# A change to a kernel

A Trainium2 kernel in Tile for eight cores. Each change is traced through the code before it is run; then its result is given, and at the end why.

## The inputs

From the reference program:

~~~python
D_MODEL = 1024
BATCH = 1
SEQ = 512
DEPTH = 1
GRID_W = 64
CTX_LEN = 256
HEAD_DIM = 64
ROPE_THETA = 10000.0
NORM_EPS = 1e-6
Q_BLOCK = 128
DIFF_HEADS = 4
DIFF_V_DIM = 2 * HEAD_DIM
DIFF_WIDTH = DIFF_HEADS * DIFF_V_DIM
GQA_Q_HEADS = 8
GQA_KV_HEADS = 2
GQA_GROUP = GQA_Q_HEADS // GQA_KV_HEADS
GQA_WIDTH = GQA_Q_HEADS * HEAD_DIM
MIX_WIDTH = DIFF_WIDTH + GQA_WIDTH
GQA_KV_WIDTH = GQA_KV_HEADS * HEAD_DIM
IN_COLS = 3 * DIFF_WIDTH + GQA_WIDTH + 2 * GQA_KV_WIDTH
_IN_SPLITS = (DIFF_WIDTH, 2 * DIFF_WIDTH, 3 * DIFF_WIDTH,
              3 * DIFF_WIDTH + GQA_WIDTH, 3 * DIFF_WIDTH + GQA_WIDTH + GQA_KV_WIDTH)
PEER_HEADS = 8
PEER_N_KEYS = 128
PEER_N_EXPERTS = PEER_N_KEYS * PEER_N_KEYS
PEER_QUERY_DIM = 256
PEER_HALF = PEER_QUERY_DIM // 2
PEER_TOPK = 16
PEER_CHUNK = 128
kernel_name = "hymba_diffattn_gqa_peer_dit"
_drawn_inputs = setup_float32
def setup_float32(seed: int = 0) -> dict:
    key = jax.random.key(0)
    ks = jax.random.split(key, 24)
    D = D_MODEL
    nrm = lambda k, shape, s: jax.random.normal(k, shape, jnp.float32) * s
    return {
        "x": nrm(ks[0], (BATCH, SEQ, D), 1.0),
        "c": nrm(ks[1], (BATCH, D), 1.0),
        "ctx": nrm(ks[2], (BATCH, CTX_LEN, D), 1.0),
        "c_ctx": nrm(ks[3], (D,), 1.0),
        "w_mod": nrm(ks[4], (DEPTH, D, 6 * D), 0.5 * D ** -0.5),
        "b_mod": nrm(ks[5], (DEPTH, 6 * D), 0.01),
        "norm1_g": 1.0 + nrm(ks[6], (DEPTH, D), 0.02),
        "norm2_g": 1.0 + nrm(ks[7], (DEPTH, D), 0.02),
        "w_in": nrm(ks[8], (DEPTH, D, IN_COLS), D ** -0.5),
        "w_out": nrm(ks[9], (DEPTH, MIX_WIDTH, D), MIX_WIDTH ** -0.5),
        "diff_lq1": nrm(ks[10], (DEPTH, HEAD_DIM), 0.1),
        "diff_lk1": nrm(ks[11], (DEPTH, HEAD_DIM), 0.1),
        "diff_lq2": nrm(ks[12], (DEPTH, HEAD_DIM), 0.1),
        "diff_lk2": nrm(ks[13], (DEPTH, HEAD_DIM), 0.1),
        "diff_subln_g": 1.0 + nrm(ks[14], (DEPTH, DIFF_V_DIM), 0.02),
        "gqa_q_norm_g": 1.0 + nrm(ks[15], (DEPTH, HEAD_DIM), 0.02),
        "gqa_k_norm_g": 1.0 + nrm(ks[16], (DEPTH, HEAD_DIM), 0.02),
        "peer_wq": nrm(ks[17], (DEPTH, D, PEER_HEADS * PEER_QUERY_DIM), D ** -0.5),
        "peer_subkeys": nrm(ks[18], (DEPTH, PEER_HEADS, 2, PEER_N_KEYS, PEER_HALF), PEER_HALF ** -0.5),
        "peer_u": nrm(ks[19], (DEPTH, PEER_N_EXPERTS, D), D ** -0.5),
        "peer_v": nrm(ks[20], (DEPTH, PEER_N_EXPERTS, D), (PEER_HEADS * PEER_TOPK) ** -0.5),
        "final_norm_g": 1.0 + nrm(ks[21], (D,), 0.02),
    }
def setup_float32(seed=0):
    import zlib
    import numpy as np
    out = dict(_drawn_inputs(seed))
    spreads = {}
    factors = {'b_mod': 5.908,
     'norm1_g': 8.0,
     'norm2_g': 8.0,
     'diff_lq1': 8.0,
     'diff_lq2': 4.989,
     'diff_subln_g': 8.0,
     'gqa_q_norm_g': 8.0,
     'gqa_k_norm_g': 8.0,
     'peer_wq': 3.715,
     'peer_subkeys': 3.704,
     'peer_u': 4.157,
     'peer_v': 3.704,
     'final_norm_g': 2.743}
    for name, (base, spread) in spreads.items():
        noise = np.random.default_rng([zlib.crc32(name.encode()), seed]).standard_normal(out[name].shape)
        drawn = base * np.exp(spread * noise) if base else spread * noise
        out[name] = __import__('jax').numpy.asarray(drawn.astype(out[name].dtype))
    for name, factor in factors.items():
        out[name] = (out[name] * factor).astype(out[name].dtype)
    return out
def setup_inputs():
    return {k: jnp.asarray(v).astype(jnp.bfloat16) for k, v in setup_float32(0).items()}
~~~

## The kernel

This version passes the check below.

~~~python
import contextlib
import math
import ml_dtypes
import numpy as np
import concourse.bass as bass
from concourse import mybir
BF = mybir.dt.bfloat16
F16 = mybir.dt.float16
F32 = mybir.dt.float32
U32 = mybir.dt.uint32
I32 = mybir.dt.int32
AF = mybir.ActivationFunctionType
OP = mybir.AluOpType
AX = mybir.AxisListType
EPS = 1e-6
LIMIT = 171008
KEEP = ("x1T", "h2", "gfr", "qT", "wq")
def input_shard_spec():
    eight = ("core_a", "core_b", "hbm")
    return {
        "peer_wq": (None, None, eight),
        "peer_subkeys": (None, eight, None, None, None),
        "peer_u": (None, eight, None),
        "peer_v": (None, eight, None),
    }
def _rope_tables():
    half = 16
    freqs = 10000.0 ** (-np.arange(half, dtype=np.float32) / half)
    n = np.arange(512)
    rows, cols = n // 64, n % 64
    cos = np.zeros((512, 64), np.float32)
    sin = np.zeros((512, 64), np.float32)
    for axis, pos in enumerate((rows, cols)):
        ang = pos.astype(np.float32)[:, None] * freqs[None, :].astype(np.float32)
        c, s = np.cos(ang), np.sin(ang)
        cos[:, axis * 32 : axis * 32 + 16] = c
        cos[:, axis * 32 + 16 : axis * 32 + 32] = c
        sin[:, axis * 32 : axis * 32 + 16] = -s
        sin[:, axis * 32 + 16 : axis * 32 + 32] = s
    tab = np.stack([cos, sin], 0).reshape(2, 4, 128, 64)
    tab = np.stack([tab * 0.125, tab], 0)
    return np.ascontiguousarray(tab.transpose(3, 0, 1, 2, 4)).reshape(128, 1024).astype(np.float32)
def kernel(tc, ins, outs):
    nc = tc.nc
    V, S, P, T, SY = nc.vector, nc.scalar, nc.gpsimd, nc.tensor, nc.sync
    out = outs[0]
    rope_d = nc.inline_tensor(_rope_tables(), name="rope_tab")
    blk = np.kron(np.eye(16, dtype=np.float32), np.ones((8, 8), np.float32))
    rsel = np.zeros((128, 8, 128), np.float32)
    for p in range(128):
        for g in range(8):
            rsel[p, g, (p % 16) * 8 + g] = 1.0
    iota = np.tile(np.arange(128, dtype=np.float32), (128, 1))
    iota16 = np.tile(np.repeat(np.arange(16, dtype=np.float32), 16), (128, 1))
    eye = np.eye(128, dtype=np.float32)
    cst = np.concatenate([eye, blk], axis=1)
    cst_d = nc.inline_tensor(np.ascontiguousarray(cst), name="cst_tab")
    bcst = np.concatenate([eye, iota16, rsel.reshape(128, 1024), iota], axis=1).astype(ml_dtypes.bfloat16)
    bcst_d = nc.inline_tensor(np.ascontiguousarray(bcst), name="bcst_tab")
    with contextlib.ExitStack() as st:
        cp = st.enter_context(tc.sbuf_pool(name="cp", bufs=1))
        fx = st.enter_context(tc.sbuf_pool(name="fx", bufs=1))
        wk = st.enter_context(tc.sbuf_pool(name="wk", bufs=2))
        ps = st.enter_context(tc.psum_pool(name="ps", bufs=1))
        def bank(shape, dt, name, tag="b"):
            return ps.tile(shape, dt, name=name, tag=tag, bufs=2)
        def bank2(name):
            return ps.tile([128, 1024], F32, name=name, tag="s2", bufs=2)
        held, freed = [], []
        def big(shape, dt, name):
            size = -(-int(np.prod(shape[1:])) * mybir.dt.size(dt) // 32) * 32
            if size <= 600 or name in KEEP:
                return fx.tile(shape, dt, name=name)
            spots = {0, LIMIT - size} | {b for _, b, _ in held} | {a - size for a, _, _ in held if a >= size}
            spots |= {e for pair in freed for e in pair}
            best = None
            for lo in spots:
                hi = lo + size
                if hi > LIMIT or any(a < hi and lo < b for a, b, _ in held):
                    continue
                age = max([n + 1 for n, (a, b) in enumerate(freed) if a < hi and lo < b], default=0)
                key = (age, lo if size > 2100 else -lo, lo)
                if best is None or key < best:
                    best = key
            assert best is not None, (name, size, sorted(held))
            lo = best[2]
            held.append((lo, lo + size, name))
            return cp.tile(shape, dt, name=name, offset=lo)
        def done(*names):
            for n in names:
                for h in [x for x in held if x[2] == n]:
                    held.remove(h)
                    freed.append(h[:2])
        mod1 = big([128, 8, 4], F32, "mod1")
        mod2 = big([128, 8, 4], F32, "mod2")
        oR = big([128, 768], F16, "oR")
        hT = [big([128, 8, 256], F16, f"hT{i}") for i in range(2)]
        cr = [big([128, 3, 16], BF, f"cr{q}") for q in range(4)]
        Gr = [big([128, 8, 256], BF, f"Gr{q}") for q in range(4)]
        pr = [[big([128, 512], BF, f"pr{q}{h}") for h in range(2)] for q in range(4)]
        yr = [big([128, 1024], BF, f"yr{q}") for q in range(4)]
        shared = [mod1[:], mod2[:], oR[:], hT[0][:], hT[1][:]] + [t[:] for t in cr + Gr + sum(pr, []) + yr]
        cc = st.enter_context(tc.collective(replica_groups=[list(range(8))], shared_outs=shared, sems=25))
        sem = list(cc.sems)
        def send(dst, src, i, **kw):
            inc = cc.remote_dma_broadcast_einops(dst, src, remote_sem=sem[i], **kw)
            cc.wait_inc(sem[i], inc, acquire=[dst])
        ms = tc.manual_schedule()
        ms.__enter__()
        S.preload_act_table_set("natural_log_exp_and_others")
        pid = SY.partition_id()
        rows = big([81, 128], BF, "rows")
        S.dma_start(out=rows[0:8, :], in_=ins["c"][0].rearrange("(k p) -> k p", p=128))
        S.dma_start(out=rows[8:16, :], in_=ins["c_ctx"][:].rearrange("(k p) -> k p", p=128))
        bcst_t = big([128, 1536], BF, "bcst_t")
        S.dma_start(out=bcst_t[:, 0:128], in_=bcst_d[:, 0:128])
        wm1 = big([128, 8, 256], BF, "wm1")
        SY.dma_start(out=wm1[:], in_=ins["w_mod"][0].rearrange("(k p) n -> p k n", p=128)[:, :, bass.ds(pid * 256, 256)])
        xn = [big([128, 2, 1024], BF, f"xn{i}") for i in range(3)]
        P.dma_start(out=rows[16:64, :], in_=ins["b_mod"][0].rearrange("(k p) -> k p", p=128))
        P.dma_start(out=rows[64:72, :], in_=ins["norm1_g"][0].rearrange("(k p) -> k p", p=128))
        SY.dma_start(out=xn[0][:], in_=ins["ctx"][0].rearrange("(q p) d -> p q d", p=128))
        x_src = ins["x"][0].rearrange("(q p) d -> p q d", p=128)
        SY.dma_start(out=xn[1][:, 0, :], in_=x_src[:, 0, :])
        idb = bcst_t[:, 0:128]
        iofx = bcst_t[:, 128:384].rearrange("p (a k) -> p a k", a=16)
        rselb = bcst_t[:, 384:1408].rearrange("p (g f) -> p g f", g=8)
        ones = big([128, 128], BF, "ones")
        P.memset(ones[:], 1.0)
        epst = big([128, 1], F32, "epst")
        P.memset(epst[:], EPS)
        QL = big([128, 4, 2, 128], F16, "QL")
        P.memset(QL[:], 0.0)
        def rsqrt_mean(dst, src, n):
            S.activation(dst, src, AF.Ln, scale=1.0 / n, bias=epst[: dst.shape[0], :])
            S.activation(dst, dst, AF.Exp, scale=-0.5)
        rp = bank([128, 16], BF, "rp")
        T.transpose(rp[:], rows[0:16, :], idb[0:16, 0:16])
        cols = big([128, 81], F32, "cols")
        sg = big([128, 16], F32, "sg")
        V.tensor_scalar_max(sg[:], rp[:], -80.0)
        S.activation(sg[:], sg[:], AF.Exp, scale=-1.0)
        V.tensor_scalar_add(sg[:], sg[:], 1.0)
        V.reciprocal(sg[:], sg[:])
        V.tensor_mul(sg[:], sg[:], rp[:])
        CV = big([128, 8, 2, 2], F16, "CV")
        sgv = sg[:].rearrange("p (w k) -> p k w", w=2)
        V.tensor_copy(CV[:, :, 0, :], sgv)
        V.tensor_sub(CV[:, :, 1, :], sgv, CV[:, :, 0, :])
        mps = bank([128, 2, 2, 2], F32, "mps")
        for j in range(2):
            for k in range(8):
                T.matmul(mps[:, j, :, :], lhsT=wm1[:, k, j * 128 : (j + 1) * 128], rhs=CV[:, k, :, :], start=(k == 0), stop=(k == 7))
        mine1 = big([128, 4], F32, "mine1")
        V.tensor_reduce(mine1[:].rearrange("p (j w) -> p j w", j=2), mps[:].rearrange("p j h w -> p j w h"), axis=AX.X, op=OP.add)
        send(mod1[:], mine1[:], 0, repeat="R p f -> S p R f")
        done("wm1")
        wi = big([128, 8, 448], BF, "wi")
        w_in = ins["w_in"][0].rearrange("(k p) n -> p k n", p=128)
        V.tensor_copy(wi[:, 0, 0:1], mine1[:, 0:1])
        rope = big([128, 2, 2, 4, 64], F32, "rope")
        rope_src = rope_d[:, :].rearrange("p (g a q d) -> p g a q d", g=2, a=2, q=4)
        gqk = big([128, 2, 64], BF, "gqk")
        for lo, n, off in ((0, 64, pid * 64 + 512), (64, 64, (pid // 4) * 64 + 2048), (128, 64, pid * 64), (192, 64, pid * 64 + 1536),
                           (256, 128, (pid // 2) * 128 + 1024), (384, 64, (pid // 4) * 64 + 2176)):
            SY.dma_start(out=wi[:, :, lo : lo + n], in_=w_in[:, :, bass.ds(off, n)])
            if lo == 192:
                SY.dma_start(out=rope[:, 1], in_=rope_src[:, 1])
                SY.dma_start(out=gqk[:, 0, :], in_=ins["gqa_q_norm_g"][0].partition_broadcast(128))
                SY.dma_start(out=gqk[:, 1, :], in_=ins["gqa_k_norm_g"][0].partition_broadcast(128))
            if lo == 64:
                SY.dma_start(out=xn[1][:, 1, :], in_=x_src[:, 1, :])
                SY.dma_start(out=xn[2][:], in_=x_src[:, 2:4, :])
        idh = big([128, 128], F16, "idh")
        V.tensor_copy(idh[:], idb)
        SY.dma_start(out=rope[:, 0], in_=rope_src[:, 0])
        wm2 = big([128, 8, 512], BF, "wm2")
        for i in range(2):
            SY.dma_start(out=wm2[:, 4 * i : 4 * i + 4, :],
                         in_=ins["w_mod"][0].rearrange("(k p) n -> p k n", p=128)[:, 4 * i : 4 * i + 4, bass.ds(pid * 512 + 2048, 512)])
        SY.dma_start(out=rows[72:80, :], in_=ins["norm2_g"][0].rearrange("(k p) -> k p", p=128))
        SY.dma_start(out=rows[80:81, :], in_=ins["diff_subln_g"][:, :])
        lamv = big([128, 4, 64], BF, "lamv")
        for i, n in enumerate(("diff_lq1", "diff_lk1", "diff_lq2", "diff_lk2")):
            SY.dma_start(out=lamv[:, i, :], in_=ins[n][0].partition_broadcast(128))
        xo = big([64, 1024], BF, "xo")
        xrr = ins["x"][0].rearrange("(q r t) d -> q r t d", q=4, r=8)
        for q in range(4):
            SY.dma_start(out=xo[q * 16 : (q + 1) * 16, :], in_=xrr[q, bass.ds(pid, 1), :, :].rearrange("r t d -> (r t) d"))
        skn = big([128, 2, 128], BF, "skn")
        SY.dma_start(out=skn[:], in_=ins["peer_subkeys"][0, 0].rearrange("a n d -> n a d"))
        fgr = big([8, 128], BF, "fgr")
        SY.dma_start(out=fgr[:], in_=ins["final_norm_g"][:].rearrange("(k p) -> k p", p=128))
        wo = big([128, 8, 1024], BF, "wo")
        for i in range(4):
            SY.dma_start(out=wo[:, 2 * i : 2 * i + 2, :], in_=ins["w_out"][0].rearrange("(k p) n -> p k n", p=128)[:, 2 * i : 2 * i + 2, :])
        wq = big([128, 8, 256], BF, "wq")
        SY.dma_start(out=wq[:], in_=ins["peer_wq"][0].rearrange("(k p) n -> p k n", p=128))
        cst_t = big([128, 256], F32, "cst_t")
        SY.dma_start(out=cst_t[:], in_=cst_d[:, :])
        SY.dma_start(out=bcst_t[:, 128:1536], in_=bcst_d[:, 128:1536])
        idf = cst_t[:, 0:128]
        blk8 = cst_t[:, 128:256]
        xT = big([128, 8, 768], BF, "xT")
        ss = big([128, 6], F32, "ss")
        rs = big([128, 6], F32, "rs")
        def sq(q):
            junk = wk.tile([128, 1024], BF, name="junk", bufs=1)
            S.activation(junk[:], xn[q // 2][:, q % 2, :], AF.Square, accum_out=ss[:, q : q + 1])
        def xtrans(q):
            xp = bank([128, 8, 128], BF, "xp", tag="u")
            for k in range(8):
                T.transpose(xp[:, k, :], xn[q // 2][:, q % 2, k * 128 : (k + 1) * 128], idb)
            return xp
        def xcopy(q, xp, copy):
            copy(xT[:, :, q * 128 : (q + 1) * 128], xp[:])
        def gram(dst, q):
            for k in range(8):
                xq = xT[:, k, q * 128 : (q + 1) * 128]
                T.matmul(dst, lhsT=xq, rhs=xq, start=(k == 0), stop=(k == 7))
        def diag(q, src):
            junkd = wk.tile([128, 128], BF, name="junkd", bufs=1)
            V.scalar_tensor_tensor(junkd[:], src, 1.0, idb, op0=OP.mult, op1=OP.mult, accum_out=ss[:, q : q + 1])
        def ln_mean(dst, src):
            S.activation(dst, src, AF.Ln, scale=1.0 / 1024, bias=epst[:])
        xcopy(0, xtrans(0), V.tensor_copy)
        sq(0)
        sq(1)
        xcopy(1, xtrans(1), S.copy)
        rp2 = bank([128, 72], BF, "rp2")
        T.transpose(rp2[:], rows[0:72, :], idb[0:72, 0:72])
        V.tensor_copy(cols[:, 16:72], rp2[:, 16:72])
        bm = cols[:, 16:64]
        n1 = cols[:, 64:72]
        xp2 = xtrans(2)
        M1 = mod1[:].rearrange("p r f -> p (r f)").rearrange("p (c w) -> p c w", w=2)
        A = big([128, 8, 2], F32, "A")
        AH = big([128, 8, 2], F32, "AH")
        AL = big([128, 8, 2], F32, "AL")
        B = big([128, 8, 2], F32, "B")
        SH = big([128, 8, 2, 2], F16, "SH")
        bc2 = lambda t: t.unsqueeze(2).to_broadcast([128, 8, 2])
        V.tensor_add(A[:], M1[:, 8:16, :], bc2(bm[:, 8:16]))
        V.tensor_add(B[:], M1[:, 0:8, :], bc2(bm[:, 0:8]))
        V.scalar_tensor_tensor(A[:], A[:], 1.0, bc2(n1), op0=OP.add, op1=OP.mult)
        V.tensor_copy(SH[:, :, :, 0], B[:])
        V.tensor_scalar_mul(AL[:], A[:], 2097153.0)
        V.tensor_sub(SH[:, :, :, 1], B[:], SH[:, :, :, 0])
        V.tensor_sub(AH[:], AL[:], A[:])
        V.tensor_sub(AH[:], AL[:], AH[:])
        V.tensor_sub(AL[:], A[:], AH[:])
        FH = [big([128, 8, 128], F16, f"FH{i}") for i in range(3)]
        FL = [big([128, 8, 128], F16, f"FL{i}") for i in range(3)]
        FV = [big([128, 8, 192], F16, f"FV{i}") for i in range(2)]
        def fold_hi(i, c0, w, ks):
            for k in ks:
                V.tensor_scalar_mul(FH[i][:, k, :], wi[:, k, c0 : c0 + 128], AH[:, k, w : w + 1])
        def fold_act(i, c0, w, ks):
            for k in ks:
                S.activation(FL[i][:, k, :], wi[:, k, c0 : c0 + 128], AF.Copy, scale=AL[:, k, w : w + 1])
        def fold(i, c0, w):
            fold_hi(i, c0, w, range(8))
            for k in range(0, 8, 2):
                V.tensor_scalar_mul(FL[i][:, k, :], wi[:, k, c0 : c0 + 128], AL[:, k, w : w + 1])
            fold_act(i, c0, w, range(1, 8, 2))
        shp = bank([128, 4, 2, 2], F32, "shp")
        shs = big([128, 4, 2], F32, "shs")
        shx = big([128, 2, 4, 2], F16, "shx")
        shb_k = big([128, 2, 128], F32, "shb_k")
        shb_v = big([128, 512], F32, "shb_v")
        COL = (0, 128, 256, 320)
        def shift(b0, b1):
            for b in range(b0, b1):
                for k in range(8):
                    T.matmul(shp[:, b, :, :], lhsT=wi[:, k, COL[b] : COL[b] + 128], rhs=SH[:, k, :, :], start=(k == 0), stop=(k == 7))
        def shift_evac(b0, b1):
            V.tensor_reduce(shs[:, b0:b1, :], shp[:, b0:b1, :, :], axis=AX.X, op=OP.add)
            V.tensor_copy(shx[:, 0, b0:b1, :], shs[:, b0:b1, :])
            V.tensor_sub(shx[:, 1, b0:b1, :], shs[:, b0:b1, :], shx[:, 0, b0:b1, :])
        def spread(dst, parts):
            for w, b, o in parts:
                i0 = 64 if b == 3 else 0
                for a in range(2):
                    T.matmul(dst[:, o : o + 128 - i0], lhsT=shx[:, a, b, w : w + 1].to_broadcast([128, 128]), rhs=idh[:, i0:128], start=(a == 0), stop=(a == 1))
        fold(1, 0, 1)
        xcopy(2, xp2, S.copy)
        del xp2
        def keep_warm(n, rhs, lhsT):
            warm = bank([128, 512], F32, "warm", tag="s2")
            for _ in range(n):
                T.matmul(warm[:], lhsT=lhsT, rhs=rhs, start=True, stop=True)
        keep_warm(2, xn[0][:, 0, 0:512], idb)
        shift(0, 1)
        xp3 = xtrans(3)
        xcopy(3, xp3, V.tensor_copy)
        del xp3
        fold(0, 0, 0)
        CT = big([128, 2, 4, 2, 64], F32, "CT")
        ST = big([128, 2, 4, 2, 64], F32, "ST")
        gkf = big([128, 2, 2, 64], F32, "gkf")
        P.tensor_copy(gkf[:, 0, :, :], gqk[:])
        gv = gqk[:].rearrange("p g (a h i) -> p g a h i", a=2, h=2)
        gs = gkf[:, 1, :, :].rearrange("p g (a h i) -> p g a h i", a=2, h=2)
        for g in range(2):
            P.tensor_copy(gs[:, g, :, 0, :], gv[:, g, :, 1, :])
            P.tensor_copy(gs[:, g, :, 1, :], gv[:, g, :, 0, :])
        for g in (1, 0):
            P.tensor_copy(CT[:, g, :, 0, :], rope[:, g, 0, :, :])
            P.tensor_copy(ST[:, g, :, 0, :], rope[:, g, 1, :, :])
            P.tensor_mul(CT[:, g, :, 1, :], rope[:, g, 0, :, :], gkf[:, 0, g : g + 1, :].to_broadcast([128, 4, 64]))
            P.tensor_mul(ST[:, g, :, 1, :], rope[:, g, 1, :, :], gkf[:, 1, g : g + 1, :].to_broadcast([128, 4, 64]))
        def fold_v(w, k0, k1):
            P.tensor_mul(FV[w][:, k0:k1, :], wi[:, k0:k1, 256:448], A[:, k0:k1, w].unsqueeze(2).to_broadcast([128, k1 - k0, 192]))
        done("xn0", "xn1", "xn2", "rope")
        Y = big([128, 2, 4, 2, 64], F32, "Y")
        Yc = big([128, 2, 2, 64], F32, "Yc")
        VV = big([128, 6, 192], F16, "VV")
        ssg = big([128, 10], F32, "ssg")
        rsg = big([128, 10], F32, "rsg")
        Z = big([128, 2, 4, 2, 64], F32, "Z")
        t2 = big([128, 2, 4, 2, 64], F32, "t2")
        sqc = big([128, 2, 64], F32, "sqc")
        QH = big([128, 4, 2, 2, 64], F16, "QH")
        KN = big([128, 6, 2, 2, 64], F16, "KN")
        KT = [big([128, 768], F16, f"KT{hd}") for hd in range(2)]
        QHT = [big([128, 2, 512], F16, f"QT{hd}") for hd in range(2)]
        PK, PQ, PV = [None] * 2, [None] * 2, [None] * 3
        def project(dst, q, parts):
            for n_, W_ in enumerate(parts):
                for k in range(8):
                    T.matmul(dst, lhsT=xT[:, k, q * 128 : (q + 1) * 128], rhs=W_[:, k, :],
                             start=(n_ == 0 and k == 0), stop=(n_ == len(parts) - 1 and k == 7))
        fh = lambda t: t.rearrange("p h d -> p (h d)")
        def split_k(sl, Zk, E=V):
            S.copy(KN[:, sl, :, 0, :], Zk)
            E.tensor_sub(KN[:, sl, :, 1, :], Zk, KN[:, sl, :, 0, :])
        def trans_k(lo, n, copy):
            kp = bank([128, 2, n * 128], F16, "kp", tag="u")
            for hd in range(2):
                for j in range(n):
                    T.transpose(kp[:, hd, j * 128 : (j + 1) * 128], KN[:, lo + j, hd, :, :].rearrange("p a d -> p (a d)"), idh[:])
            for hd in range(2):
                (copy or (S.copy if hd else V.tensor_copy))(KT[hd][:, lo * 128 : (lo + n) * 128], kp[:, hd, :])
        def split_q_hi(sl):
            zf = Z[:, 0, sl, :, :].rearrange("p q h d -> p (q h) d")
            qh = QH[:, sl, :, :, :].rearrange("p q h a d -> p (q h) a d")
            for a in range(2):
                S.copy(qh[:, :, a, :], zf)
        def split_q_lo(sl):
            V.tensor_sub(QL[:, sl, :, 0:64], Z[:, 0, sl, :, :], QH[:, sl, :, 0, :])
        def trans_q(a):
            qps = []
            for hd in range(2):
                qp = bank([128, 2, 256], F16, "qp", tag="u")
                for j in range(2):
                    T.transpose(qp[:, 0, j * 128 : (j + 1) * 128], QH[:, 2 * a + j, hd, :, :].rearrange("p a d -> p (a d)"), idh[:])
                    T.transpose(qp[:, 1, j * 128 : (j + 1) * 128], QL[:, 2 * a + j, hd, :], idh[:])
                qps.append(qp)
            return qps
        def evac_q(a, qps):
            for hd in range(2):
                (S.copy if hd else V.tensor_copy)(QHT[hd][:, :, a * 256 : (a + 1) * 256], qps[hd][:])
        def rope_views(g, j):
            sl = slice(2 * j, 2 * j + 2)
            f = lambda t: t[:, g, sl, :, :].rearrange("p q h d -> p (q h d)")
            hv = lambda t: f(t).rearrange("p (a h i) -> p a h i", h=2, i=16)
            return sl, f, hv
        sqxs = {}
        def rope_t2(g, j):
            sl, f, hv = rope_views(g, j)
            sqx = sqxs[g, j] = wk.tile([128, 2, 64], F32, name="sqx", bufs=2)
            S.activation(sqx[:], Y[:, g, sl, 1, :], AF.Square)
            V.tensor_mul(hv(t2)[:, :, 0, :], hv(Y)[:, :, 1, :], hv(ST)[:, :, 0, :])
            V.tensor_mul(hv(t2)[:, :, 1, :], hv(Y)[:, :, 0, :], hv(ST)[:, :, 1, :])
        def rope_red(g, j, o):
            V.tensor_reduce(ssg[:, o : o + 2], sqxs[g, j][:], axis=AX.X, op=OP.add)
        def rope_swap(g, j, o):
            rope_t2(g, j)
            rope_red(g, j, o)
        def rope_mul(g, j, E=V):
            sl, f, hv = rope_views(g, j)
            E.tensor_mul(f(Z), f(Y), f(CT))
        def rope_add(g, j, E=V):
            sl, f, hv = rope_views(g, j)
            E.tensor_add(f(Z), f(Z), f(t2))
        def rope_sum(g, j):
            rope_mul(g, j)
            rope_add(g, j)
        def rope_norm(g, j, o, E=V):
            Zg = Z[:, g, 2 * j : 2 * j + 2, 1, :]
            E.tensor_mul(Zg, Zg, rsg[:, o : o + 2].unsqueeze(2).to_broadcast([128, 2, 64]))
        def rs_norm(o, n):
            rsqrt_mean(rsg[:, o : o + n], ssg[:, o : o + n], 64)
        def evac(g, j):
            src, off = (PK[j], shb_k[:, 0, :]) if g else (PQ[j], shb_v[:, 0:128])
            (PK if g else PQ)[j] = None
            for i in range(2):
                q = 2 * j + i
                V.scalar_tensor_tensor(fh(Y[:, g, q, :, :]), src[:, i * 128 : (i + 1) * 128], rs[:, 2 + q : 3 + q], off, op0=OP.mult, op1=OP.add)
        def project_v(t):
            if PV[t // 2] is None:
                PV[t // 2] = bank([128, 384], F32, "pv")
            project(PV[t // 2][:, (t % 2) * 192 : (t % 2 + 1) * 192], t, (FV[1 if t < 2 else 0],))
        def evac_v(t):
            o = 320 if t < 2 else 128
            V.scalar_tensor_tensor(VV[:, t, :], PV[t // 2][:, (t % 2) * 192 : (t % 2 + 1) * 192], rs[:, t : t + 1],
                                   shb_v[:, o : o + 192], op0=OP.mult, op1=OP.add)
            if t % 2:
                PV[t // 2] = None
        def mod2_part(mps2, j):
            for k in range(8):
                T.matmul(mps2[:, j, :], lhsT=wm2[:, k, j * 128 : (j + 1) * 128], rhs=CV[:, k, :, 0], start=(k == 0), stop=(k == 7))
        shift_evac(0, 1)
        PKc = bank([128, 768], F32, "pkc", tag="s2")
        for q in range(2):
            project(PKc[:, q * 128 : (q + 1) * 128], q, (FH[1], FL[1]))
        PK[0] = bank([128, 256], F32, "pk0", tag="s2")
        sq(4)
        for q in (2, 3):
            gram(PKc[:, q * 128 + 256 : q * 128 + 384], q)
        for q in (2, 3):
            diag(q, PKc[:, q * 128 + 256 : q * 128 + 384])
        project(PK[0][:, 0:128], 2, (FH[0], FL[0]))
        sk = bank([128, 256], F32, "sk")
        spread(sk, ((0, 0, 0), (1, 0, 128)))
        rsqrt_mean(rs[:, 0:4], ss[:, 0:4], 1024)
        S.copy(shb_k[:].rearrange("p w n -> p (w n)"), sk[:])
        project(PK[0][:, 128:256], 3, (FH[0], FL[0]))
        xp4 = xtrans(4)
        xp5 = xtrans(5)
        sq(5)
        for q in range(2):
            V.scalar_tensor_tensor(fh(Yc[:, q, :, :]), PKc[:, q * 128 : (q + 1) * 128], rs[:, q : q + 1], shb_k[:, 1, :], op0=OP.mult, op1=OP.add)
        xcopy(4, xp4, S.copy)
        evac(1, 0)
        del PKc
        S.activation(sqc[:], Yc[:, :, 1, :], AF.Square)
        rope_t2(1, 0)
        xcopy(5, xp5, V.tensor_copy)
        del xp4, xp5
        shift(1, 4)
        shift_evac(1, 4)
        rope_red(1, 0, 4)
        V.tensor_reduce(ssg[:, 6:8], sqc[:], axis=AX.X, op=OP.add)
        fold_act(2, 128, 0, range(0, 2))
        fold_hi(2, 128, 0, range(0, 8))
        rs_norm(4, 4)
        rsqrt_mean(rs[:, 4:6], ss[:, 4:6], 1024)
        fold_act(2, 128, 0, range(2, 8))
        PK[1] = bank([128, 256], F32, "pk1", tag="u")
        for q in (2, 3):
            project(PK[1][:, (q - 2) * 128 : (q - 1) * 128], 2 + q, (FH[0], FL[0]))
        sv = bank([128, 512], F32, "sv")
        spread(sv, ((0, 1, 0), (0, 2, 128), (0, 3, 256), (1, 2, 320), (1, 3, 448)))
        evac(1, 1)
        rope_mul(1, 0, P)
        rope_add(1, 0, P)
        rope_norm(1, 0, 4, P)
        P.tensor_mul(Yc[:, :, 1, :], Yc[:, :, 1, :], rsg[:, 6:8].unsqueeze(2).to_broadcast([128, 2, 64]))
        P.tensor_mul(Yc[:, :, 1, :], Yc[:, :, 1, :], gkf[:, 0, 1:2, :].to_broadcast([128, 2, 64]))
        rope_t2(1, 1)
        split_k(slice(2, 4), Z[:, 1, 0:2, :, :], P)
        rope_mul(1, 1)
        rope_add(1, 1)
        rope_red(1, 1, 8)
        S.copy(shb_v[:], sv[:])
        rs_norm(8, 2)
        split_k(slice(0, 2), Yc[:], P)
        del sv, sk
        for k in range(0, 8, 2):
            fold_v(0, k, k + 2)
        PQ[0] = bank([128, 256], F32, "pq0", tag="u")
        for q in range(2):
            project(PQ[0][:, q * 128 : (q + 1) * 128], 2 + q, (FH[2], FL[2]))
        PQ[1] = bank([128, 256], F32, "pq1", tag="s2")
        for q in range(2):
            project(PQ[1][:, q * 128 : (q + 1) * 128], 4 + q, (FH[2], FL[2]))
        evac(0, 0)
        rope_norm(1, 1, 8)
        rope_t2(0, 0)
        rope_red(0, 0, 0)
        rope_mul(0, 0)
        rope_add(0, 0)
        S.copy(KN[:, 4:6, :, 0, :], Z[:, 1, 2:4, :, :])
        rs_norm(0, 2)
        rope_norm(0, 0, 0)
        split_q_hi(slice(0, 2))
        V.tensor_sub(KN[:, 4:6, :, 1, :], Z[:, 1, 2:4, :, :], KN[:, 4:6, :, 0, :])
        split_q_lo(slice(0, 2))
        trans_k(0, 4, None)
        keep_warm(2, xT[:, 0, 0:512], idb)
        trans_k(4, 2, V.tensor_copy)
        for k in range(0, 8, 2):
            fold_v(1, k, k + 2)
        qps = trans_q(0)
        evac_q(0, qps)
        evac(0, 1)
        lam_init = 0.8 - 0.6 * math.exp(0.0)
        pre = bank([128, 896], BF, "pre")
        T.transpose(pre[:, 0:81], rows[0:81, :], idb[0:81, 0:81])
        xop = pre[:, 96:608].rearrange("p (k t) -> p k t", k=8)
        for k in range(8):
            T.transpose(xop[:, k, :], xo[:, k * 128 : (k + 1) * 128], idb[0:64, 0:64])
        for a in range(2):
            T.transpose(pre[:, 608 + a * 128 : 736 + a * 128], skn[:, a, :], idb)
        T.transpose(pre[:, 864:872], fgr[:], idb[0:8, 0:8])
        rope_t2(0, 1)
        rope_red(0, 1, 2)
        rs_norm(2, 2)
        rope_mul(0, 1)
        V.tensor_copy(cols[:, 72:81], pre[:, 72:81])
        fgc = big([128, 8], F32, "fgc")
        V.tensor_copy(fgc[:], pre[:, 864:872])
        n2 = cols[:, 72:80]
        subg = big([128, 1], F32, "subg")
        V.tensor_scalar_mul(subg[:], cols[:, 80:81], 1.0 - lam_init)
        xoT = big([128, 8, 64], BF, "xoT")
        S.copy(xoT[:].rearrange("p k t -> p (k t)"), pre[:, 96:608])
        skT = big([128, 2, 128], BF, "skT")
        S.copy(skT[:].rearrange("p a n -> p (a n)"), pre[:, 608:864])
        del pre, xop
        done("FH0", "FH1", "FH2", "FL0", "FL1", "FL2")
        osb = big([128, 4, 192], F16, "osb")
        pts = [big([128, 768], F16, f"pt{i}") for i in range(4)]
        pTs = [big([128, 768], F16, f"pT{i}") for i in range(3)]
        st_ = {}
        sps, pps = {}, {}
        def score(u):
            hd, q = u % 2, u // 2
            sp = sps[u] = bank2("sp")
            for a in range(2):
                lq = QHT[hd][:, a, q * 128 : (q + 1) * 128]
                T.matmul(sp[:, 0:512], lhsT=lq, rhs=KT[hd][:, 0:512], start=(a == 0), stop=(a == 1))
                T.matmul(sp[:, 512:768], lhsT=lq, rhs=KT[hd][:, 512:768], start=(a == 0), stop=(a == 1))
        def soft(u):
            sp = sps.pop(u)
            nm = wk.tile([128, 1], F32, name="nm", bufs=4)
            V.tensor_reduce(nm[:], sp[:, 0:768], axis=AX.X, op=OP.max, negate=True)
            sm = wk.tile([128, 1], F32, name="sm", bufs=6)
            S.activation(pts[u % 4][:], sp[:, 0:768], AF.Exp, bias=nm[:], accum_out=sm[:])
            st_[u] = sm
        def ptrans(u):
            pp = pps[u] = bank([128, 768], F16, "pp", tag="u")
            for kt in range(6):
                T.transpose(pp[:, kt * 128 : (kt + 1) * 128], pts[u % 4][:, kt * 128 : (kt + 1) * 128], idh[:])
        def pcopy(u):
            (S.copy if u == 2 else V.tensor_copy)(pTs[u % 3][:], pps.pop(u)[:])
            V.reciprocal(st_[u][:], st_[u][:])
        def values(u):
            hd, q = u % 2, u // 2
            c0, c1 = (0, 128) if hd == 0 else (128, 192)
            op_ = bank([128, 128], F32, "op_")
            for kt in range(6):
                T.matmul(op_[:, 0 : c1 - c0], lhsT=pTs[u % 3][:, kt * 128 : (kt + 1) * 128], rhs=VV[:, kt, c0:c1], start=(kt == 0), stop=(kt == 5))
            S.activation(osb[:, q, c0:c1], op_[:, 0 : c1 - c0], AF.Copy, scale=st_[u][:])
        lpr = big([128, 2, 64], F32, "lpr")
        ls = big([128, 2], F32, "ls")
        nlam = big([128, 1], F32, "nlam")
        pick = big([128, 2, 64], BF, "pick")
        pick32 = big([128, 64], F32, "pick32")
        def lam(step):
            if step == 0:
                lv = lamv[:].rearrange("p (a b) d -> p a b d", b=2)
                V.tensor_mul(lpr[:], lv[:, :, 0, :], lv[:, :, 1, :])
            elif step == 1:
                V.tensor_reduce(ls[:], lpr[:], axis=AX.X, op=OP.add)
                S.activation(ls[:], ls[:], AF.Exp)
            elif step == 2:
                V.scalar_tensor_tensor(nlam[:], ls[:, 1:2], -lam_init, ls[:, 0:1], op0=OP.add, op1=OP.subtract)
            elif step == 3:
                idw = idb.rearrange("p (r s t) -> p r s t", r=4, s=2)
                V.scalar_tensor_tensor(pick32[:].rearrange("p (r t) -> p r t", r=4), idw[:, :, 1, :], nlam[:], idw[:, :, 0, :], op0=OP.mult, op1=OP.add)
            elif step == 4:
                V.tensor_copy(pick[:, 0, :], pick32[:])
            else:
                V.tensor_sub(pick[:, 1, :], pick32[:], pick[:, 0, :])
        score(0)
        score(1)
        soft(0)
        project_v(4)
        project_v(5)
        project_v(0)
        soft(1)
        rope_add(0, 1)
        rope_norm(0, 1, 2)
        split_q_hi(slice(2, 4))
        evac_v(4)
        evac_v(5)
        split_q_lo(slice(2, 4))
        score(2)
        ptrans(0)
        soft(2)
        pcopy(0)
        project_v(1)
        score(3)
        ptrans(1)
        pcopy(1)
        soft(3)
        project_v(2)
        qps = trans_q(1)
        evac_q(1, qps)
        del qps
        project_v(3)
        for t in range(4):
            evac_v(t)
        done("xT", "wi", "FV0", "FV1")
        for u in range(4, 8):
            score(u)
            soft(u)
            values(u - 4)
            ptrans(u - 2)
            pcopy(u - 2)
            lam(u - 4)
        values(4)
        ptrans(6)
        pcopy(6)
        lam(4)
        ptrans(7)
        values(5)
        pcopy(7)
        lam(5)
        values(6)
        values(7)
        mps2 = bank([128, 4, 2], F32, "mps2", tag="s2")
        for j in range(4):
            mod2_part(mps2, j)
        mine2 = big([128, 4], F32, "mine2")
        send(oR[:], osb[:].rearrange("p q d -> p (q d)"), 2, rearrange="R (S p) f -> S (R p) f")
        V.tensor_reduce(mine2[:], mps2[:], axis=AX.X, op=OP.add)
        send(mod2[:], mine2[:], 1, repeat="R p f -> S p R f")
        del mps2
        done("KN", "QH", "QL", "KT0", "KT1", "QT0", "QT1", "VV", "pt0", "pt1", "pt2", "pt3", "pT0", "pT1", "pT2")
        done("CT", "ST", "Y", "Yc", "Z", "t2", "sqc", "gkf", "shb_k", "shb_v", "wm2")
        u_src = ins["peer_u"][0].rearrange("(i p) d -> p i d", p=128)
        uT, uns = [], []
        def u_load(c, after=None):
            uT.append(big([128, 8, 256], BF, f"uT{c}"))
            uns.append(big([128, 2, 1024], BF, f"un{c}"))
            if after is not None:
                P.tensor_copy(uns[c][:, 0, 0:1], after)
            SY.dma_start(out=uns[c][:], in_=u_src[:, c * 2 : c * 2 + 2, :])
        ups = {}
        def u_mm(i, tag="u"):
            up = ups[i] = bank([128, 8, 128], BF, "up", tag=tag)
            for k in range(8):
                T.transpose(up[:, k, :], uns[i // 2][:, i % 2, k * 128 : (k + 1) * 128], idb)
        def u_copy(i, eng):
            eng(uT[i // 2][:, :, (i % 2) * 128 : (i % 2 + 1) * 128], ups.pop(i)[:])
            if i % 2 == 1:
                done(f"un{i // 2}")
        def u_trans(i, eng, tag="u"):
            u_mm(i, tag)
            u_copy(i, eng)
        for c in range(4):
            u_load(c)
        u_trans(0, V.tensor_copy)
        u_trans(1, V.tensor_copy)
        oRv = oR[:].rearrange("p (q d) -> p q d", q=4)
        dp = bank([128, 4, 64], F32, "dp", tag="s2")
        gp = bank([128, 4, 64], F32, "gp")
        idv = idh[:].rearrange("p (r s t) -> p r s t", r=4, s=2)
        for q in range(4):
            for i in range(2):
                T.matmul(dp[:, q, :], lhsT=oRv[:, q, 0:128], rhs=pick[:, i, :], start=(i == 0), stop=(i == 1))
        for s in range(2):
            for q in range(4):
                T.matmul(gp[s * 64 : (s + 1) * 64, q, :], lhsT=oRv[:, q, 128:192], rhs=idv[:, :, s, :], start=True, stop=True)
        OT = big([128, 2, 4, 4, 16], F16, "OT")
        odf = dp[:].rearrange("p q f -> p (q f)")
        sqd = big([128, 256], BF, "sqd")
        S.activation(sqd[:], odf, AF.Square)
        V.tensor_copy(OT[:, 1, :, :, :], gp[:].rearrange("p q (r t) -> p q r t", r=4))
        del gp
        u_mm(2)
        dsp = bank([128, 256], F32, "dsp")
        T.matmul(dsp[:], lhsT=ones[:], rhs=sqd[:], start=True, stop=True)
        for c in range(4, 8):
            u_load(c, sqd[:, 0:1])
        iox = big([128, 128, 16], BF, "iox")
        P.tensor_copy(iox[:], bcst_t[:, 1408:1536].unsqueeze(2).to_broadcast([128, 128, 16]))
        ebase = big([128, 16], F32, "ebase")
        P.memset(ebase[:], math.e)
        xps_ = bank([128, 8, 64], F32, "xps_")
        def out_proj(part):
            for dt in range(8):
                for h in range(4):
                    T.matmul(xps_[:, dt, :], lhsT=wo[:, part * 4 + h, dt * 128 : (dt + 1) * 128], rhs=OT[:, part, :, h, :],
                             start=(part == 1 and dt == 0 and h == 0), stop=(part == 0 and dt == 7 and h == 3))
        out_proj(1)
        rsd = big([128, 256], F32, "rsd")
        rsqrt_mean(rsd[:], dsp[:], 128)
        u_copy(2, S.copy)
        u_mm(3)
        V.scalar_tensor_tensor(OT[:, 0, :, :, :].rearrange("p q h t -> p (q h t)"), odf, subg[:],
                               rsd[:], op0=OP.mult, op1=OP.mult)
        out_proj(0)
        u_copy(3, V.tensor_copy)
        del dp, odf
        for i in range(4, 6):
            u_mm(i)
        m2 = big([128, 32], F32, "m2")
        V.tensor_add(m2[:], mod2[:].rearrange("p r f -> p (r f)"), bm[:, 16:48])
        g1, B2, g2 = m2[:, 0:8], m2[:, 8:16], m2[:, 24:32]
        reps = [big([128, 16, 8], F32, f"rep{a}") for a in range(2)]
        for a, src in enumerate((g2, fgc[:])):
            P.tensor_copy(reps[a][:], src.unsqueeze(1).to_broadcast([128, 16, 8]))
        A2 = big([128, 8], F32, "A2")
        V.scalar_tensor_tensor(A2[:], m2[:, 16:24], 1.0, n2, op0=OP.add, op1=OP.mult)
        x1T = big([128, 8, 64], F32, "x1T")
        sq1 = big([128, 8, 64], BF, "sq1")
        xa = big([128, 8, 64], F32, "xa")
        xst = big([128, 4, 16, 8], F32, "xst")
        halves = [slice(0, 4), slice(4, 8)]
        for hs in halves:
            V.tensor_mul(x1T[:, hs, :], xps_[:, hs, :], g1[:, hs].unsqueeze(2).to_broadcast([128, 4, 64]))
        for hs in halves:
            V.tensor_add(x1T[:, hs, :], x1T[:, hs, :], xoT[:, hs, :])
            S.activation(sq1[:, hs, :], x1T[:, hs, :], AF.Square)
        P.tensor_copy(xst[:], x1T[:].rearrange("p g (q t) -> p q t g", q=4))
        V.tensor_mul(xa[:], x1T[:], A2[:].unsqueeze(2).to_broadcast([128, 8, 64]))
        s1p = bank([128, 64], F32, "s1p")
        for k in range(8):
            T.matmul(s1p[:], lhsT=ones[:], rhs=sq1[:, k, :], start=(k == 0), stop=(k == 7))
        for i in range(6, 8):
            u_mm(i, "s2")
        rs2 = big([128, 64], F32, "rs2")
        rsqrt_mean(rs2[:], s1p[:], 1024)
        h2 = big([128, 8, 64], F16, "h2")
        for i, hs in enumerate(halves):
            V.tensor_mul(xa[:, hs, :], xa[:, hs, :], rs2[:].unsqueeze(1).to_broadcast([128, 4, 64]))
            V.tensor_add(h2[:, hs, :], xa[:, hs, :], B2[:, hs].unsqueeze(2).to_broadcast([128, 4, 64]))
            send(hT[i][:], h2[:, hs, :].rearrange("p k t -> p (k t)"), (3, 24)[i], repeat="R p f -> S p R f")
        done("wo", "osb", "xoT", "OT", "sqd", "rsd", "sq1", "xa", "xo")
        act = big([128, 4, 16, 128], BF, "act")
        xpg = bank([128, 4, 128], F32, "xpg")
        for q in range(4):
            T.transpose(xpg[:, q, :], xst[:, q, :, :].rearrange("p t g -> p (t g)"), idf)
        gfp = bank([128, 2, 128], F32, "gfp")
        for a in range(2):
            T.transpose(gfp[:, a, :], reps[a][:].rearrange("p t g -> p (t g)"), idf)
        u_copy(4, S.copy)
        u_mm(8)
        x1g = big([128, 4, 128], F32, "x1g")
        S.copy(x1g[:], xpg[:])
        u_copy(6, S.copy)
        u_mm(10, "s2")
        gfr = big([128, 2, 128], F32, "gfr")
        S.copy(gfr[:], gfp[:])
        u_copy(5, V.tensor_copy)
        u_mm(9)
        u_copy(8, S.copy)
        u_copy(7, V.tensor_copy)
        u_mm(11, "s2")
        u_copy(10, S.copy)
        u_copy(9, V.tensor_copy)
        u_copy(11, V.tensor_copy)
        del xpg, gfp
        def hk(k):
            return hT[k // 4][:, :, k % 4 * 64 : (k % 4 + 1) * 64]
        qT = big([128, 2, 4, 8, 16], F16, "qT")
        qps_ = [bank([128, 8, 4, 16], F32, "qp_") for _ in range(2)]
        def queries(half):
            for a in range(2):
                for k in range(4 * half, 4 * half + 4):
                    T.matmul(qps_[a][:], lhsT=wq[:, k, a * 128 : (a + 1) * 128], rhs=hk(k), start=(k == 0), stop=(k == 7))
        queries(0)
        queries(1)
        for a in range(2):
            qp_ = qps_[a]
            (S.copy if a else V.tensor_copy)(qT[:, a, :, :, :].rearrange("p q r t -> p r q t"), qp_[:])
        del qp_, qps_
        scs, parts = {}, {}
        def route_scores(q):
            sc = bank([128, 2, 128], F32, "sc")
            for a in range(2):
                T.matmul(sc[:, a, :], lhsT=qT[:, a, q, :, :].rearrange("p r t -> p (r t)"), rhs=skT[:, a, :], start=True, stop=True)
            scs[q] = sc
        def route_top(q):
            sc = scs[q]
            v16 = wk.tile([128, 2, 16], F32, name="v16")
            ix = wk.tile([128, 2, 16], U32, name="ix")
            w1 = wk.tile([128, 2, 128], F32, name="w1", bufs=1)
            both = range(2)
            for a in both:
                V.max(v16[:, a, 0:8], sc[:, a, :])
            for a in both:
                V.match_replace(w1[:, a, :], in_to_replace=v16[:, a, 0:8], in_values=sc[:, a, :], imm_value=-3e38)
            for a in both:
                V.max_index(ix[:, a, 0:8], v16[:, a, 0:8], sc[:, a, :])
            for a in both:
                V.max(v16[:, a, 8:16], w1[:, a, :])
            for a in both:
                V.max_index(ix[:, a, 8:16], v16[:, a, 8:16], w1[:, a, :])
            ixf = wk.tile([128, 2, 16], BF, name="ixf")
            V.tensor_copy(ixf[:], ix[:])
            cand = wk.tile([128, 16, 16], F32, name="cand")
            V.tensor_tensor(cand[:], v16[:, 0, :].unsqueeze(2).to_broadcast([128, 16, 16]),
                            v16[:, 1, :].unsqueeze(1).to_broadcast([128, 16, 16]), op=OP.add)
            cf = cand[:].rearrange("p a b -> p (a b)")
            best = wk.tile([128, 16], F32, name="best")
            pos = wk.tile([128, 16], U32, name="pos")
            w2 = wk.tile([128, 256], F32, name="w2")
            V.max(best[:, 0:8], cf)
            V.max_index(pos[:, 0:8], best[:, 0:8], cf)
            V.match_replace(w2[:], in_to_replace=best[:, 0:8], in_values=cf, imm_value=-3e38)
            V.max(best[:, 8:16], w2[:])
            V.max_index(pos[:, 8:16], best[:, 8:16], w2[:])
            ex = wk.tile([128, 16], F32, name="ex")
            zs = wk.tile([128, 1], F32, name="zs")
            V.tensor_scalar(ex[:], best[:], best[:, 0:1], None, op0=OP.subtract)
            P.tensor_tensor(ex[:], ebase[:], ex[:], op=OP.pow)
            ab = wk.tile([128, 2, 16], U32, name="ab")
            V.tensor_scalar(ab[:, 0, :], pos[:], 4, None, op0=OP.logical_shift_right)
            V.tensor_scalar(ab[:, 1, :], pos[:], 15, None, op0=OP.bitwise_and)
            abf = wk.tile([128, 2, 16], BF, name="abf")
            V.tensor_copy(abf[:], ab[:])
            ct = wk.tile([128, 3, 16], BF, name="ct")
            eq = wk.tile([128, 2, 16, 16], BF, name="eq")
            V.tensor_tensor(eq[:], abf[:].unsqueeze(2).to_broadcast([128, 2, 16, 16]),
                            iofx.unsqueeze(1).to_broadcast([128, 2, 16, 16]), op=OP.is_equal)
            V.tensor_mul(eq[:], eq[:], ixf[:].unsqueeze(3).to_broadcast([128, 2, 16, 16]))
            with nc.allow_low_precision("key indices below 128 are exact in bf16"):
                V.tensor_reduce(ct[:, 0:2, :], eq[:].rearrange("p c a k -> p c k a"), axis=AX.X, op=OP.add)
            parts[q] = ct, ex, zs
        def route_gate(q):
            ct, ex, zs = parts[q]
            V.tensor_reduce(zs[:], ex[:], axis=AX.X, op=OP.add)
            V.reciprocal(zs[:], zs[:])
            V.tensor_scalar_mul(ct[:, 2, :], ex[:], zs[:])
        def route_send(q):
            ct = parts[q][0]
            tp = bank([16, 3, 128], BF, "tp")
            for a in range(3):
                T.transpose(tp[:, a, :], ct[:, a, :], idb)
            cto = wk.tile([16, 3, 128], BF, name="cto", bufs=4)
            V.tensor_copy(cto[:], tp[:])
            send(cr[q][:], cto[:], 4 + q, rearrange="R k c (S t) -> S (R k) c t")
        hot = {}
        def one_hot(q):
            At = big([128, 128, 16], BF, f"At{q}")
            Bt = big([128, 128, 16], BF, f"Bt{q}")
            bc = lambda c: cr[q][:, c, :].unsqueeze(1).to_broadcast([128, 128, 16])
            V.tensor_tensor(Bt[:], iox[:], bc(1), op=OP.is_equal)
            V.tensor_tensor(At[:], iox[:], bc(0), op=OP.is_equal)
            hot[q] = At, Bt, big([128, 8, 16, 16], BF, f"Gs{q}")
        def one_hot_gate(q):
            At = hot[q][0]
            V.tensor_tensor(At[:], At[:], cr[q][:, 2, :].unsqueeze(1).to_broadcast([128, 128, 16]), op=OP.mult)
        def gates(q, part, n):
            At, Bt, Gs = hot[q]
            for g in range(part * n, part * n + n, n):
                gps = bank2("gps")[:].rearrange("p (t f) -> p t f", t=8) if n == 8 else bank([128, 4, 128], F32, "gps4", tag="u")[:]
                for t in range(n):
                    T.matmul(gps[:, t, :], lhsT=Bt[:, :, g + t], rhs=At[:, :, g + t], start=True, stop=True)
                S.copy(Gs[:, :, :, g : g + n].rearrange("p s i t -> p t (s i)"), gps)
            if part == 16 // n - 1:
                send(Gr[q][:], Gs[:].rearrange("p s i t -> p s (i t)"), 8 + q, rearrange="R p S f -> S p R f")
                done(f"At{q}", f"Bt{q}", f"Gs{q}")
        vt = []
        v_src = ins["peer_v"][0].rearrange("(i p) d -> p i d", p=128)
        def expert_in(i):
            ap_ = bank([128, 8, 4, 16], F32, "ap_", tag="u")
            for k in range(8):
                T.matmul(ap_[:], lhsT=uT[i // 2][:, k, (i % 2) * 128 : (i % 2 + 1) * 128], rhs=hk(k), start=(k == 0), stop=(k == 7))
            S.activation(act[:, :, i, :].rearrange("p q (r t) -> p r q t", t=16), ap_[:], AF.Gelu)
            if i % 2 == 0:
                t = big([128, 2, 1024], BF, f"vt{i // 2}")
                S.copy(t[:, 0, 0:1], act[:, 0, i, 0:1])
                SY.dma_start(out=t[:], in_=v_src[:, i : i + 2, :])
                vt.append(t)
            else:
                done(f"uT{i // 2}")
        Ws = {}
        def weigh(q, lo, hi):
            if lo == 0:
                Ws[q] = big([128, 16, 128], BF, f"W{q}")
            V.tensor_mul(Ws[q][:, lo:hi, :].rearrange("p i (r t) -> p i r t", t=16),
                         act[:, q, lo:hi, :].rearrange("p i (r t) -> p i r t", t=16),
                         Gr[q][:].rearrange("p r (i t) -> p i r t", t=16)[:, lo:hi])
        u_trans(12, S.copy, "s2")
        route_scores(0)
        route_scores(1)
        route_top(0)
        route_gate(0)
        for i in range(16):
            if 0 < i < 4:
                u_trans(12 + i, S.copy, "s2")
            expert_in(i)
            if i == 3:
                route_send(0)
                route_top(1)
                one_hot(0)
                route_gate(1)
                one_hot_gate(0)
            if i == 7:
                route_scores(2)
                route_send(1)
                route_top(2)
                one_hot(1)
                route_gate(2)
                one_hot_gate(1)
            if i in (8, 9):
                gates(0, i - 8, 8)
            if i == 11:
                route_scores(3)
                weigh(0, 0, 8)
            if i in (13, 14):
                gates(1, i - 13, 8)
            if i == 12:
                route_send(2)
                route_top(3)
        S.preload_act_table_set("natural_log_exp_and_others")
        weigh(0, 8, 16)
        route_gate(3)
        one_hot(2)
        ysum = {}
        def finish_sum(q):
            rp_ = bank([128, 128], F32, "rp_")
            for g in range(8):
                T.matmul(rp_[:], lhsT=rselb[:, g, :], rhs=pr[q][g // 4][:, g % 4 * 128 : (g % 4 + 1) * 128], start=(g == 0), stop=(g == 7))
            y = wk.tile([128, 128], F32, name="y")
            V.tensor_mul(y[:], rp_[:], gfr[:, 0, :])
            V.tensor_add(y[:], y[:], x1g[:, q, :])
            ysq = wk.tile([128, 128], F32, name="ysq")
            ys = wk.tile([128, 1], F32, name="ys")
            S.activation(ysq[:], y[:], AF.Square, accum_out=ys[:])
            ysum[q] = y, ys
        def finish_norm(q):
            y, ys = ysum[q]
            yp = bank([128, 1], F32, "yp")
            T.matmul(yp[:], lhsT=blk8, rhs=ys[:], start=True, stop=True)
            yr_s = wk.tile([128, 1], F32, name="yr_s")
            rsqrt_mean(yr_s[:], yp[:], 1024)
            yo = wk.tile([128, 128], BF, name="yo")
            V.scalar_tensor_tensor(yo[:], y[:], yr_s[:], gfr[:, 1, :], op0=OP.mult, op1=OP.mult)
            send(yr[q][:], yo[:], 20 + q, repeat="R (p g) f -> S (R p) (g f)", sizes={"g": 8})
            SY.dma_start(out=out[0, q * 128 : (q + 1) * 128, :], in_=yr[q][:])
        for q in range(4):
            for h in range(2):
                n = 2 * q + h
                vp = bank([128, 512], F32, "vp", tag="s2")
                pb = wk.tile([128, 512], BF, name="pb", bufs=4)
                for i in range(16):
                    if n == 0 and i == 8:
                        one_hot_gate(2)
                        route_send(3)
                        weigh(1, 0, 16)
                        one_hot(3)
                        one_hot_gate(3)
                    if i % 4 == 0 and 16 < 16 * n + i <= 48:
                        part = (16 * n + i - 20) // 4
                        gates(2 + part // 4, part % 4, 4)
                    if i == 8 and q and h:
                        finish_norm(q - 1)
                    T.matmul(vp[:], lhsT=Ws[q][:, i, :], rhs=vt[i // 2][:, i % 2, h * 512 : (h + 1) * 512], start=(i == 0), stop=(i == 15))
                S.copy(pb[:], vp[:])
                send(pr[q][h][:], pb[:], 12 + n, rearrange="R (S p) f -> S (R p) f")
                if h == 0 and q:
                    finish_sum(q - 1)
                    if q < 3:
                        weigh(q + 1, 0, 16)
        finish_sum(3)
        finish_norm(3)
        ms.__exit__(None, None, None)
~~~

## The check

Each version is built for the chip and then run in the instruction-level simulator with its race detector on. The run must end, and the outputs must be finite and agree with the reference within bounds. A version can fail by a data race, a semaphore race, a deadlock, NaN or inf, wrong values, a read of memory that it has not written, or a refusal by the build. The simulator fills memory that was never written with NaN and refuses most reads of bytes that still belong to an earlier tile. Tile gives a tile its slot at its first write; tiles of one tag take their slots in the order in which the code first writes them, while other ready work may be reordered; a deadlock over slots is found when the kernel is built.

## Change 1, to the kernel above

~~~diff
--- before.py
+++ after.py
@@ -349,17 +349,16 @@
         def split_q_lo(sl):
             V.tensor_sub(QL[:, sl, :, 0:64], Z[:, 0, sl, :, :], QH[:, sl, :, 0, :])
         def trans_q(a):
-            qps = []
+            qps = bank([128, 2, 2, 256], F16, "qp")
             for hd in range(2):
-                qp = bank([128, 2, 256], F16, "qp", tag="u")
+                qp = qps[:, hd, :, :]
                 for j in range(2):
                     T.transpose(qp[:, 0, j * 128 : (j + 1) * 128], QH[:, 2 * a + j, hd, :, :].rearrange("p a d -> p (a d)"), idh[:])
                     T.transpose(qp[:, 1, j * 128 : (j + 1) * 128], QL[:, 2 * a + j, hd, :], idh[:])
-                qps.append(qp)
             return qps
         def evac_q(a, qps):
             for hd in range(2):
-                (S.copy if hd else V.tensor_copy)(QHT[hd][:, :, a * 256 : (a + 1) * 256], qps[hd][:])
+                (S.copy if hd else V.tensor_copy)(QHT[hd][:, :, a * 256 : (a + 1) * 256], qps[:, hd, :, :])
         def rope_views(g, j):
             sl = slice(2 * j, 2 * j + 2)
             f = lambda t: t[:, g, sl, :, :].rearrange("p q h d -> p (q h d)")
~~~

### Trace

1. Hunk, first part: `trans_q` replaces two tiles `bank([128, 2, 256], F16, "qp", tag="u")` by one `bank([128, 2, 2, 256], F16, "qp")`. The tag becomes the default `"b"`, with `bufs=2`; `qp` becomes a view `qps[:, hd, :, :]`. The `append` goes. Second part: `evac_q` reads `qps[:, hd, :, :]`. Callers are `trans_q(0)` and `trans_q(1)`. No semaphore index or SBUF shape moves.

2. Size and indices. 2 x 2 x 256 F16 values are 1024 x 2 = 2048 bytes, exactly one bank. For hd=0, j=0 the writes go to columns 0:128 of planes 0 and 1; for hd=1, j=1 to 128:256 of both. All 1024 columns are written before the copies read. The copy shape is [128, 2, 256] on both sides, as `QHT[hd][:, :, a*256:(a+1)*256]` needs. Legal.

3. Does sharing one bank between two readers collide? `evac_q` reads hd=0 on V and hd=1 on S, now in one bank. The Trainium skill's PSUM page says even two reads by different engines in one bank and quadrant collide. Both reads are of one tile, and Tile serializes same-bank accesses of two engines within a tensor. The transposes are 2-byte, with even, unit-step runs, and do not accumulate, so clearing bits in the bank hurts nothing. Closed.

4. When is a slot given back: with the Python name, or after the last access? The name `qps` from `trans_q(0)` stays bound until the second call returns, while `ptrans(0)` and `ptrans(1)` took both `"u"` slots in the original. With name-bound release that passing order could not run, so the last access releases.

5. Tag `"b"` at `trans_q(0)`. Earlier tiles are `rp`, `mps`, `rp2`, `shp`, `sk`, `sv`. `shp` ends at `shift_evac(1, 4)`, `sk` at `S.copy(shb_k...)`, `sv` at `S.copy(shb_v[:], sv[:])`, all traced earlier than `trans_q(0)`. A slot is therefore available; `evac_q(0, qps)` follows directly, then `pre` is taken. No cycle on the first trip.

6. Tag `"b"` between the calls. `pre` ends at the `skT` copy. `project_v(4)` takes PV[2] and `project_v(5)` uses the same tile. `project_v(0)` takes PV[0]. `evac_v(4)`, `evac_v(5)` finish PV[2]. `project_v(1)` fills the second half of PV[0]. `project_v(2)` takes PV[1], in the slot PV[2] left. Now both slots are occupied: PV[0] and PV[1].

7. Second trip: can `trans_q(1)` get a slot? The lines are `project_v(2)`, `qps = trans_q(1)`, `evac_q(1, qps)`, `del qps`, `project_v(3)`, `for t in range(4): evac_v(t)`. PV[0] has its last reads in `evac_v(0)` and `evac_v(1)`; PV[1] still awaits `project_v(3)` and then `evac_v(2)`, `evac_v(3)`. Neither tile has been read by this point. The new `qps` is a third tile under `bufs=2`.

8. Follow the waits. The first transpose of `trans_q(1)` on T needs PV[0] released, hence `evac_v(1)` on V. On V, `evac_q(1, qps)` issues its hd=0 `V.tensor_copy` before `evac_v(0)`. That copy needs the transposes. So T waits for V's `evac_v(1)`, V waits in front of it at the copy, and the copy waits for T. The skill's TensorE page gives VectorE a strict FIFO queue, so V cannot step past it.

9. Could the scheduler hoist `evac_v(0)` and `evac_v(1)`, whose inputs `rs`, `shb_v` and PV[0] are ready? Free reordering would break the cycle. The whole body is under `ms = tc.manual_schedule()`, entered before the first instruction and left on the last line; the hand-interleaved code relies on its written order. Its implementation is not printed, which leaves some doubt. In the earlier form these transposes used `"u"`, whose prior tiles `ptrans(0)` and `ptrans(1)` were already copied by `pcopy`.

10. Remaining tag `"u"` only loses tiles, so `kp`, `pp` and later `up` meet less pressure. No unwritten read appears.

11. Weighing: size, layout and bank sharing close. The slot cycle at `trans_q(1)` between PV[0], PV[1] and `qps` is certain in written order and would be met at build, before values exist. The forecast is a deadlock.

Verdict before the run: it deadlocks (chance of passing: 8 in 100).

### Result

The version deadlocked.

~~~text
concourse.bass_interp.DeadlockException: Deadlock detected!
Tile un1_1133 (needed by I-1134, InstDMACopy from kernel.py::640) is waiting for a slot of tag 'offset=79872 bytes=4096 bufs=1 align_bytes=32' of pool 'cp' (bufs=1); live tiles on the bytes of that tag's free slots: xT_239.
Tile qp_906 (needed by I-907, InstMatmult from kernel.py::356) is waiting for a slot of tag 'b' of pool 'ps' (bufs=2); all of that tag's slots are held by pv_833, pv_897.
If the tiles on a line above must be live at the same time, raise bufs= for their tag or give some of them another tag.
If tiles on the same bytes must be live at the same time, give one of them other bytes, for example with offset= or a larger ring window.
Core 0, ins I-908, InstMatmult from kernel.py::357 deadlocked waiting for instruction I-907, InstMatmult from kernel.py::356 to start in instruction I-908
Core 0, ins I-909, InstMatmult from kernel.py::356 deadlocked waiting for instruction I-908, InstMatmult from kernel.py::357 to start in instruction I-909
Core 0, ins I-909, InstMatmult from kernel.py::356 deadlocked waiting for instruction I-907, InstMatmult from kernel.py::356 to start in instruction I-909
Core 0, ins I-910, InstMatmult from kernel.py::357 deadlocked waiting for instruction I-908, InstMatmult from kernel.py::357 to start in instruction I-910
Core 0, ins I-910, InstMatmult from kernel.py::357 deadlocked waiting for instruction I-907, InstMatmult from kernel.py::356 to start in instruction I-910
Core 0, ins I-911, InstMatmult from kernel.py::356 deadlocked waiting for instruction I-908, InstMatmult from kernel.py::357 to start in instruction I-911
Core 0, ins I-911, InstMatmult from kernel.py::356 deadlocked waiting for instruction I-907, InstMatmult from kernel.py::356 to start in instruction I-911
Core 0, ins I-911, InstMatmult from kernel.py::356 deadlocked waiting for instruction I-909, InstMatmult from kernels/tile_own_4
~~~

## Trying a fix

Steps 7 and 8 found it: `qp_906`, first written by I-907, is `trans_q(1)`'s tile; `pv_833` is PV[0], `pv_897` PV[1]. `un1_1133` waits behind `xT_239`. The message is cut. PV[0] needs evacuation before `trans_q(1)`; moving its two `evac_v` calls keeps the change's tag.

~~~diff
--- before.py
+++ after.py
@@ -597,9 +597,11 @@
         soft(3)
         project_v(2)
+        evac_v(0)
+        evac_v(1)
         qps = trans_q(1)
         evac_q(1, qps)
         del qps
         project_v(3)
-        for t in range(4):
+        for t in range(2, 4):
             evac_v(t)
         done("xT", "wi", "FV0", "FV1")
~~~

`project_v(0)` and `project_v(1)` precede the moved calls, so `evac_v(1)` can finish and free PV[0] for the first transpose. PV[1] keeps the other "b" slot until `evac_v(3)`. `project_v(3)` then runs, `xT` is released and `un1` can load. The calculations and byte totals stay the same. The remaining risk is a later fault hidden by this deadlock, perhaps around the bank that V and S both read; Tile serializes those reads, so it weighs little. Chance of passing: 94 in 100.

The patched version passed the check.

The run confirms that reading PV[0] out before `trans_q(1)` ends the circle, and no fault hidden behind it showed in the check; the patched version was not run on a chip. The patch cures the fault and keeps the one-bank tile and tag `"b"`. It adds a wait: the second transposes now wait for `evac_v(1)` on Vector. Another place to mend is the tag in `trans_q`, for the second call.

## Why change 1 failed

A tile starts only when a slot of its tag is free, as the message's own wording shows, and under `tc.manual_schedule()` the read that frees the slot must not be written behind work on the same engine that needs the new tile. Before the change, `tag="u"` protected these lines: its earlier `pp` tiles are read by `pcopy(0)` and `pcopy(1)` before `trans_q(1)`.

On a chip. The build stops while the instructions are being ordered, so no program exists and nothing reaches a chip.

The trace in hindsight. Steps 6 to 8 decided it and hold. Step 10 names `kp` and `up` wrongly: both `kp` tiles are written before the first `qp`, and the two tiles of tag `"u"` before the first `up` are those of `ptrans(6)` and `ptrans(7)` in either version, so their waits for tag `"u"` do not change.

Step 4 rested on an inference, that the last access frees a slot although the name `qps` stays bound. The message fits it, because the first `qp` is not among the listed holders. Step 9 left open whether the evacuations could be hoisted under `tc.manual_schedule()`, whose code is not printed; the deadlock settles that they were not. The failing build did not reach the bank-sharing answer of step 3; the patched version keeps the shared tile and passed the check.

To carry over. When a tile is moved to another PSUM tag, count that tag's live tiles at every call, and check that at least one slot is freed by reads that do not wait for the new tile, whether through data or through the written order on any engine. Here the reads of PV[0] stood behind the new tile's copy on Vector, and PV[1] still needed `project_v(3)`, which stood behind the new tile's transposes on Tensor.
